# Shorter weight staging ring, deeper modulation ring, rescheduled modulation steps and reductions, and layer normalisation shared between two engines

A Trainium2 kernel in raw Bass, reviewed for correctness before it was run.

## The reference

~~~python
import math
import jax, jax.numpy as jnp
from jax import lax
import numpy as np
D_MODEL = 2048
BATCH = 1
SEQ = 256
DEPTH = 2
HEAD_DIM = 128
N_ATTN_HEADS = D_MODEL // (2 * HEAD_DIM)
N_CONV_GROUPS = D_MODEL // (2 * HEAD_DIM)
D_ATTN = N_ATTN_HEADS * HEAD_DIM
D_CONV = N_CONV_GROUPS * HEAD_DIM
D_MIX = D_ATTN + D_CONV
D_IN = 3 * D_ATTN + 3 * D_CONV
SPLIT_POINTS = (D_ATTN, 2 * D_ATTN, 3 * D_ATTN, 3 * D_ATTN + D_CONV, 3 * D_ATTN + 2 * D_CONV)
D_FF = 4 * D_MODEL
CONV_WIDTH = 3
DILATED_CONFIGS = ((128, 1), (512, 4), (2048, 16))
BAND_BLOCK = 128
ROPE_THETA = 10000.0
DEEPNORM_ALPHA = (2 * DEPTH) ** 0.25
DEEPNORM_BETA = (8 * DEPTH) ** -0.25
MOD_SCALE = 0.1
LN_EPS = 1e-5
RMS_EPS = 1e-6
NEG_INF = -1e30
kernel_name = "hymba_dilated_attn_shortconv_deepnorm_adaln"
def _layer_norm(x, g, b):
    xf = x.astype(jnp.float32)
    mu = jnp.mean(xf, axis=-1, keepdims=True)
    var = jnp.mean(jnp.square(xf - mu), axis=-1, keepdims=True)
    y = (xf - mu) * lax.rsqrt(var + LN_EPS) * g.astype(jnp.float32) + b.astype(jnp.float32)
    return y.astype(x.dtype)
def _group_rms_norm(x, g):
    b, s, d = x.shape
    xf = x.astype(jnp.float32).reshape(b, s, d // HEAD_DIM, HEAD_DIM)
    xf = xf * lax.rsqrt(jnp.mean(jnp.square(xf), axis=-1, keepdims=True) + RMS_EPS)
    return (xf.reshape(b, s, d) * g.astype(jnp.float32)).astype(x.dtype)
def _rotary(t):
    s, dh = t.shape[2], t.shape[3]
    inv_freq = ROPE_THETA ** (-jnp.arange(0, dh, 2, dtype=jnp.float32) / dh)
    ang = jnp.arange(s, dtype=jnp.float32)[:, None] * inv_freq[None, :]
    cos = jnp.concatenate([jnp.cos(ang), jnp.cos(ang)], axis=-1)
    sin = jnp.concatenate([jnp.sin(ang), jnp.sin(ang)], axis=-1)
    tf = t.astype(jnp.float32)
    t1, t2 = jnp.split(tf, 2, axis=-1)
    rot = jnp.concatenate([-t2, t1], axis=-1)
    return (tf * cos + rot * sin).astype(t.dtype)
def _dilated_branch(q, k, v, window, dilation):
    b, h, s, dh = q.shape
    span = window // dilation
    seg = s // dilation
    nblk = -(-seg // BAND_BLOCK)
    pad = nblk * BAND_BLOCK - seg
    def to_blocks(t):
        t = t.reshape(b, h, seg, dilation, dh).transpose(0, 1, 3, 2, 4)
        t = jnp.pad(t, ((0, 0), (0, 0), (0, 0), (0, pad), (0, 0)))
        return t.reshape(b, h, dilation, nblk, BAND_BLOCK, dh)
    def with_prev(t):
        prev = jnp.pad(t[:, :, :, :-1], ((0, 0), (0, 0), (0, 0), (1, 0), (0, 0), (0, 0)))
        return jnp.concatenate([prev, t], axis=4)
    qb = to_blocks(q)
    kk = with_prev(to_blocks(k))
    vv = with_prev(to_blocks(v))
    scores = jnp.einsum('bhrnqd,bhrnkd->bhrnqk', qb, kk,
                        preferred_element_type=jnp.float32) * (dh ** -0.5)
    qi = jnp.arange(BAND_BLOCK)[:, None]
    kj = jnp.arange(2 * BAND_BLOCK)[None, :]
    dist = BAND_BLOCK + qi - kj
    band = (dist >= 0) & (dist <= span)
    has_prev = (jnp.arange(nblk)[:, None, None] > 0) | (kj[None] >= BAND_BLOCK)
    valid = band[None] & has_prev
    scores = jnp.where(valid, scores, NEG_INF)
    lse = jax.nn.logsumexp(scores, axis=-1)
    probs = jnp.exp(scores - lse[..., None])
    out = jnp.einsum('bhrnqk,bhrnkd->bhrnqd', probs, vv.astype(jnp.float32))
    out = out.reshape(b, h, dilation, nblk * BAND_BLOCK, dh)[:, :, :, :seg]
    out = out.transpose(0, 1, 3, 2, 4).reshape(b, h, s, dh)
    lse = lse.reshape(b, h, dilation, nblk * BAND_BLOCK)[..., :seg]
    lse = lse.transpose(0, 1, 3, 2).reshape(b, h, s)
    return out, lse
def _dilated_mixture(q, k, v):
    outs, lses = [], []
    for window, dilation in DILATED_CONFIGS:
        o, l = _dilated_branch(q, k, v, window, dilation)
        outs.append(o)
        lses.append(l)
    weights = jax.nn.softmax(jnp.stack(lses, axis=0), axis=0)
    return jnp.sum(weights[..., None] * jnp.stack(outs, axis=0), axis=0)
def _causal_short_conv(h, w):
    s = h.shape[1]
    hp = jnp.pad(h, ((0, 0), (CONV_WIDTH - 1, 0), (0, 0)))
    return sum(w[i] * hp[:, i:i + s] for i in range(CONV_WIDTH))
def setup_inputs(seed: int = 0) -> dict:
    key = jax.random.key(seed)
    ks = jax.random.split(key, 16)
    f32 = jnp.float32
    col_scale = jnp.ones((D_IN,), f32).at[2 * D_ATTN:3 * D_ATTN].set(DEEPNORM_BETA)
    return {
        "x": jax.random.normal(ks[0], (BATCH, SEQ, D_MODEL), f32),
        "c": jax.random.normal(ks[1], (BATCH, D_MODEL), f32),
        "w_in": jax.random.normal(ks[2], (DEPTH, D_MODEL, D_IN), f32) * (D_MODEL ** -0.5) * col_scale,
        "conv_w": jax.random.normal(ks[3], (DEPTH, CONV_WIDTH, D_CONV), f32) * (CONV_WIDTH ** -0.5),
        "mix_norm_g": 1.0 + 0.02 * jax.random.normal(ks[4], (DEPTH, D_MIX), f32),
        "w_out": jax.random.normal(ks[5], (DEPTH, D_MIX, D_MODEL), f32) * (D_MIX ** -0.5) * DEEPNORM_BETA,
        "w_mod": jax.random.normal(ks[6], (DEPTH, D_MODEL, 6 * D_MODEL), f32) * (D_MODEL ** -0.5) * MOD_SCALE,
        "b_mod": 0.01 * jax.random.normal(ks[7], (DEPTH, 6 * D_MODEL), f32),
        "ln1_g": 1.0 + 0.02 * jax.random.normal(ks[8], (DEPTH, D_MODEL), f32),
        "ln1_b": 0.01 * jax.random.normal(ks[9], (DEPTH, D_MODEL), f32),
        "w_ff1": jax.random.normal(ks[10], (DEPTH, D_MODEL, D_FF), f32) * (D_MODEL ** -0.5) * DEEPNORM_BETA,
        "w_ff2": jax.random.normal(ks[11], (DEPTH, D_FF, D_MODEL), f32) * (D_FF ** -0.5) * DEEPNORM_BETA,
        "ln2_g": 1.0 + 0.02 * jax.random.normal(ks[12], (DEPTH, D_MODEL), f32),
        "ln2_b": 0.01 * jax.random.normal(ks[13], (DEPTH, D_MODEL), f32),
    }
def reference(x, c, w_in, conv_w, mix_norm_g, w_out, w_mod, b_mod,
              ln1_g, ln1_b, w_ff1, w_ff2, ln2_g, ln2_b):
    b, s, _ = x.shape
    cond = jax.nn.silu(c)
    def heads(t):
        return t.reshape(b, s, N_ATTN_HEADS, HEAD_DIM).transpose(0, 2, 1, 3)
    for l in range(DEPTH):
        mod = cond @ w_mod[l] + b_mod[l]
        sh1, sc1, g1, sh2, sc2, g2 = jnp.split(mod[:, None, :], 6, axis=-1)
        u = x * (1.0 + sc1) + sh1
        proj = u @ w_in[l]
        q, k, v, gate_b, gate_c, h_in = jnp.split(proj, SPLIT_POINTS, axis=-1)
        attn = _dilated_mixture(_rotary(heads(q)), _rotary(heads(k)), heads(v))
        attn = attn.transpose(0, 2, 1, 3).reshape(b, s, D_ATTN).astype(x.dtype)
        conv = gate_b * _causal_short_conv(gate_c * h_in, conv_w[l])
        mixed = _group_rms_norm(jnp.concatenate([attn, conv], axis=-1), mix_norm_g[l])
        x = _layer_norm(DEEPNORM_ALPHA * x + (1.0 + g1) * (mixed @ w_out[l]), ln1_g[l], ln1_b[l])
        u = x * (1.0 + sc2) + sh2
        ff = jnp.square(jax.nn.relu(u @ w_ff1[l])) @ w_ff2[l]
        x = _layer_norm(DEEPNORM_ALPHA * x + (1.0 + g2) * ff, ln2_g[l], ln2_b[l])
    return x
_drawn_inputs = setup_inputs
def setup_inputs(seed=0):
    import zlib
    import numpy as np
    out = dict(_drawn_inputs(seed))
    spreads = {}
    factors = {'mix_norm_g': 5.493, 'ln1_b': 3.199, 'ln2_b': 3.284}
    for name, (base, spread) in spreads.items():
        noise = np.random.default_rng([zlib.crc32(name.encode()), seed]).standard_normal(out[name].shape)
        drawn = base * np.exp(spread * noise) if base else spread * noise
        out[name] = __import__('jax').numpy.asarray(drawn.astype(out[name].dtype))
    for name, factor in factors.items():
        out[name] = (out[name] * factor).astype(out[name].dtype)
    return out
~~~

## The kernel before

This version passed the check below.

Parts that the change does not touch are left out, as marked.

~~~python
from contextlib import ExitStack
import numpy as np
import concourse.bass as bass
from concourse import mybir
F32 = mybir.dt.float32
F32R = mybir.dt.float32r
ALU = mybir.AluOpType
ACT = mybir.ActivationFunctionType
AX_X = mybir.AxisListType.X
P = 128
D = 2048
SEQ = 256
T = SEQ // P
DEPTH = 2
HEADS = 8
FF = 4 * D
LN_EPS, RMS_EPS, NEG_INF = 1e-5, 1e-6, -1e30
ALPHA = float((2 * DEPTH) ** 0.25)
SCALE = float(P) ** -0.5
KC = D // P
GK = 2
GROUPS = KC // GK
NCOL = 512
GW = GK * NCOL
AHEAD = 4
U_IN = (6 * D // 2) // NCOL
U_OUT = D // NCOL
U_MIX = U_IN + U_OUT
BLOCKS = FF // D
U_LAYER = U_MIX + 2 * BLOCKS * (D // NCOL)
SLAB = 1024
SC = SLAB // P
SLABS = DEPTH * 6 * D // SLAB
START_SLABS = 2 * D // SLAB
MIX_SLABS = 6
MIX_MOD_AT = (0, 1, 2, 4, 5, 6)
FF_MOD_AT = (1, 3, 4, 6)
SPLITS = 56
LOOP_H = (0, 2, 4, 6)
MOD_LAYER = MIX_SLABS + 8
HEAD_AT = [[20 + 24 * g + 2 * h for h in range(4)] for g in range(2)]
Q_AT = [10, 34]
K_AT = [18, 42]
O_AT = [35, 59]
Z_AT = [66, 90]
B_AT = [72, 96]
SSQ_AT = [74, 98]
R_AT = [76, 100]
RED_AT = [22, 43, 65, 86, 107]
GATE_AT = 54
def transpose_jobs():
    at, n = {}, 0
    def add(name, count):
        nonlocal n
        at[name] = n
        n += count
    for layer in range(DEPTH):
        modded = layer < DEPTH - 1
        if layer == 0:
            add("start", START_SLABS)
# ... lines 61 to 78 left out
def build(nc, x, cond_c, ln_cols, w_in, w_out, w_ff1, w_ff2, w_mod, b_mod, conv_w, mix_g, ln1_g, ln1_b,
          ln2_g, ln2_b, cos, sin, mask, ident, out):
    JOB = transpose_jobs()
    ctx = ExitStack()
    with ctx:
        def sb(name, shape, dt=F32):
            return ctx.enter_context(nc.sbuf_tensor(name, shape, dt))
        def sem(name):
            return ctx.enter_context(nc.semaphore(name))
        raw = sb("raw", [P, GROUPS, GW])
        w_hi = sb("w_hi", [P, AHEAD, GW], F32R)
        w_lo = sb("w_lo", [P, AHEAD, GW], F32R)
        u_hi = sb("u_hi", [P, KC, SEQ], F32R)
        u_lo = sb("u_lo", [P, KC, SEQ], F32R)
        m_hi = sb("m_hi", [P, KC, SEQ], F32R)
        m_lo = sb("m_lo", [P, KC, SEQ], F32R)
        xt = sb("xt", [P, T, D])
        gate = sb("gate", [P, D])
        mod_raw = sb("mod_raw", [P, 2, SLAB])
        mod_acc = sb("mod_acc", [P, 2, SLAB])
        Z = sb("Z", [P, 8200])
        start_raw = Z[:, 0:8 * SLAB].rearrange("p (s n) -> p s n", n=SLAB)
        utmp = Z[:, 0:1024].rearrange("p (s n) -> p s n", s=2)
        hid = Z[:, 1024:2048].rearrange("p (t n) -> p t n", t=T)
        lngb = Z[:, 4096:8192].rearrange("p (s a n) -> p s a n", s=4, a=2)
        acc = Z[:, 4096:8192].rearrange("p (t n) -> p t n", t=T)
        S = Z[:, 0:768].rearrange("p (s n) -> p s n", s=2)
        PT = Z[:, 768:1536].rearrange("p (s n) -> p s n", s=2)
        rtmp = Z[:, 1536:2048]
        A = Z[:, 2048:3072].rearrange("p (t n) -> p t n", t=T)
        B = Z[:, 3072:4096].rearrange("p (t n) -> p t n", t=T)
        V = Z[:, 4096:5120].rearrange("p (t n) -> p t n", t=T)
        KT = Z[:, 5120:6144].rearrange("p (h n) -> p h n", h=4)
        Y = KT
        ZT = Z[:, 6144:7176].rearrange("p (h n) -> p h n", h=4)
        QT = Z[:, 6144:7168].rearrange("p (h n) -> p h n", h=4)
        O = Z[:, 7176:8200].rearrange("p (t n) -> p t n", t=T)
# ... lines 116 to 142 left out
        rsum = sb("rsum", [P, 8])
        rinv = sb("rinv", [P, 8])
        ssq = sb("ssq", [P, 8])
        banks = [ctx.enter_context(nc.psum_tensor(f"bank{i}", [P, NCOL], F32)) for i in range(8)]
        pacc = [banks[0:2], banks[2:4]]
        tb = banks[4:6]
        sbank, obank = banks[6], banks[7]
        small_in = sem("small_in")
        x_in = sem("x_in")
        raw_in = [sem(f"raw_in{j}") for j in range(GROUPS)]
        start_in = [sem(f"start_in{j}") for j in range(8)]
        mod_in = [sem(f"mod_in{j}") for j in range(2)]
        gb_in = [sem(f"gb_in{j}") for j in range(4)]
        hi_ready = sem("hi_ready")
        lo_ready = sem("lo_ready")
        pair_used = sem("pair_used")
        mod_used = sem("mod_used")
        cond_exp = sem("cond_exp")
        cond_ready = sem("cond_ready")
        ones_ready = sem("ones_ready")
        acc_read = [sem(f"acc_read{i}") for i in range(2)]
# ... lines 164 to 173 left out
        rope_ready = sem("rope_ready")
        rinv_ready = sem("rinv_ready")
        o_ready = sem("o_ready")
        var_ready = sem("var_ready")
        sd_ready = sem("sd_ready")
        sq_ready = sem("sq_ready")
        rms_ready = sem("rms_ready")
        norm_ready = sem("norm_ready")
        xhat_ready = sem("xhat_ready")
        x_ready = sem("x_ready")
        hid_ready = sem("hid_ready")
        acc_zero = sem("acc_zero")
        act_step = sem("act_step")
        dve_step = sem("dve_step")
        stored = sem("stored")
        block = ctx.enter_context(nc.Block())
        def norm_index(fill):
            return 6 * ((fill - 1) // 2) + (4 if fill % 2 else 5)
        def at(b, per, const):
# ... lines 193 to 195 left out
        @block.sync
        def _(sp):
            small = [(idn[:], ident), (cs[:], cos), (sn[:], sin), (msk[:], mask), (mod_b[:], b_mod),
                     (mixg[:], mix_g), (cw[:], conv_w), (cc_in[:], cond_c), (lnc[:], ln_cols)]
            for dst, src in small:
                sp.dma_start(dst, src).then_inc(small_in, 16)
            sp.dma_start(xt[:], x.rearrange("(t p) n -> p t n", p=P)).then_inc(x_in, 16)
            sp.wait_ge(mod_used, 44)
            def load(weights, row, unit, j, free=True):
                if free:
                    sp.wait_ge(lo_ready, 8 * (unit - 1) + j + 1)
                sp.dma_start(raw[:, j:j + 1, :],
                             weights[bass.ds(row, 1), :, :].rearrange("a p n -> p a n")).then_inc(raw_in[j], 16)
            for layer in range(DEPTH):
                base = U_LAYER * layer
                if layer == 0:
                    for j in range(GROUPS):
                        load(w_in, j, 0, j, free=False)
                first = 1 if layer == 0 else 0
                with sp.Fori(first, U_IN) as u:
                    for j in range(GROUPS):
                        load(w_in, (u + layer * U_IN) * GROUPS + j, u + base, j)
                with sp.Fori(0, U_OUT) as u:
                    for j in range(GROUPS):
                        load(w_out, (u + layer * U_OUT) * GROUPS + j, u + (base + U_IN), j)
                with sp.Fori(0, BLOCKS) as b:
                    for half, weights in enumerate((w_ff1, w_ff2)):
# ... lines 223 to 226 left out
            for s in range(4):
                sp.wait_ge(x_ready, 4 * (2 * DEPTH - 1) + s + 1)
                sp.dma_start(out.rearrange("(t p) n -> p t n", p=P)[:, :, s * NCOL:(s + 1) * NCOL],
                             xt[:, :, s * NCOL:(s + 1) * NCOL]).then_inc(stored, 16)
            sp.wait_ge(stored, 16 * 4)
        @block.gpsimd
        def _(pool):
            def chunk(row):
                return w_mod[bass.ds(row, 1), :, :].rearrange("a p n -> p a n")
            for k in range(8):
                pool.dma_start(start_raw[:, k:k + 1, :], chunk(k)).then_inc(start_in[k], 16)
            with pool.Fori(1, 2 * START_SLABS) as r:
                for k in range(8):
                    pool.wait_ge(mod_used, 8 * r + (k - 7))
                    pool.dma_start(start_raw[:, k:k + 1, :], chunk(r * 8 + k)).then_inc(start_in[k], 16)
            first = START_SLABS * KC
            for k in range(2):
                pool.dma_start(mod_raw[:, k:k + 1, :], chunk(first + k)).then_inc(mod_in[k], 16)
            with pool.Fori(1, (SLABS - START_SLABS) * KC // 2) as r:
                for k in range(2):
                    pool.wait_ge(mod_used, 2 * r + (first + k - 1))
                    pool.dma_start(mod_raw[:, k:k + 1, :], chunk(r * 2 + (first + k))).then_inc(mod_in[k], 16)
        @block.scalar
        def _(act):
            step = [0]
            def sync(ins):
                ins.then_inc(act_step, 1)
                step[0] += 1
                act.wait_ge(act_step, step[0])
            def prepare(unit, j, first=False):
                act.wait_ge(raw_in[j], 16 * (unit + 1))
                if not first:
                    act.wait_ge(pair_used, 8 * unit + (j - AHEAD + 1))
                nc.scalar.activation(w_hi[:, j % AHEAD, :], raw[:, j, :], ACT.Copy).then_inc(hi_ready, 1)
            def ahead(unit, j):
                prepare(unit + (j + AHEAD) // GROUPS, (j + AHEAD) % GROUPS)
            def split(n, slot, job, bank, dst, chunk, affine=None):
                wait_job(act, job)
                if affine is None:
                    act.wait_ge(split_ready, n - 1)
                    nc.scalar.activation(utmp[:, slot, :], tb[bank][:], ACT.Copy).then_inc(t_read[bank], 1)
                else:
                    if not (isinstance(n, int) and n < 2):
# ... lines 270 to 275 left out
                    ins.then_inc(t_read[bank], 1)
            def split_high(read, slot, bank, dst, chunk):
                act.wait_ge(t_read[bank], read)
                nc.scalar.activation(dst[:, chunk:chunk + 2, :], utmp[:, slot, :], ACT.Copy).then_inc(split_hi, 1)
            def fill_job(fill, i):
                job = JOB[("fill", fill)] + i
# ... lines 282 to 285 left out
            def load_gb(fill):
                g, b = (ln1_g, ln1_b) if fill % 2 else (ln2_g, ln2_b)
                layer = (fill - 1) // 2
                for s in range(4):
                    for a, src in enumerate((g, b)):
                        act.dma_start(lngb[:, s, a, :], src[layer:layer + 1, s * NCOL:(s + 1) * NCOL]
                                      .to_broadcast([P, NCOL])).then_inc(gb_in[s], 16)
            def normalise(fill, s):
                if s == 0:
                    act.wait_ge(norm_ready, fill + 1)
                for t in range(T):
                    sl = xt[:, t, s * NCOL:(s + 1) * NCOL]
                    nc.scalar.activation(sl, sl, ACT.Identity, bias=nmu[:, t:t + 1],
                                         scale=rst[:, t:t + 1]).then_inc(xhat_ready, 1)
            def deviation(n):
                act.wait_ge(var_ready, n + 1)
                nc.scalar.activation(sd[:], ve[:], ACT.Sqrt).then_inc(sd_ready, 1)
            def fill_unit(fill, unit, side):
                if fill:
                    deviation(norm_index(fill))
                    normalise(fill, 0)
                    normalise(fill, 1)
                if fill == 0:
                    act.wait_ge(norm_ready, 1)
                fill_job(fill, 0)
                fill_job(fill, 1)
# ... lines 312 to 323 left out
            def relu_square(b, u0):
                par = u0 % 2
                act.wait_ge(pair_used, at(b, 64, 8 * u0 + 8))
                for t in range(T):
                    ins = nc.scalar.activation(hid[:, t, :], pacc[par][t][:], ACT.Relu)
                ins.then_inc(acc_read[par], 1)
                act.wait_ge(acc_read[par], at(b, 4, u0 // 2 + 1))
                nc.scalar.activation(hid[:], hid[:], ACT.Square).then_inc(hid_ready, 1)
            def mixer(layer):
                base = U_LAYER * layer
                def side(u, j):
                    p = 8 * u + j
                    for g in range(2):
                        for name, at, dst in (("q", Q_AT[g], QT), ("k", K_AT[g], KT)):
                            if p == at:
                                for i in range(2):
                                    job = JOB[(name, layer, g)] + i
                                    wait_job(act, job)
                                    nc.scalar.activation(dst[:, 2 * i:2 * i + 2, :], tb[job % 2][:],
                                                         ACT.Copy).then_inc(t_read[job % 2], 1)
                        if p == 8 * (3 * g + 2) + 7:
                            act.wait_ge(pair_used, 8 * (base + u + 1))
# ... lines 346 to 348 left out
                        for h in range(4):
# ... lines 350 to 358 left out
                            if p == start + 3:
                                job = JOB[("p", layer, 4 * g + h)]
                                wait_job(act, job)
                                nc.scalar.activation(PT[:, h % 2, :], tb[job % 2][:, 0:3 * P],
                                                     ACT.Copy).then_inc(t_read[job % 2], 1)
                            if p == start + 5:
                                act.wait_ge(o_done, 10 * layer + 4 * g + h + 1)
# ... lines 366 to 370 left out
                                nc.scalar.activation(O[:, :, h * P:(h + 1) * P],
                                                     obank[:, 0:T * P].rearrange("p (t n) -> p t n", t=T),
                                                     ACT.Copy).then_inc(o_read, 1)
                        if p == HEAD_AT[g][3] + 6:
                            deviation(6 * layer + g)
# ... lines 376 to 388 left out
                        if p == Z_AT[g]:
                            for i in range(2):
                                job = JOB[("z", layer, g)] + i
                                wait_job(act, job)
                                nc.scalar.activation(ZT[:, 2 * i:2 * i + 2, 2:2 + SEQ],
                                                     tb[job % 2][:].rearrange("p (c n) -> p c n", c=2),
                                                     ACT.Copy).then_inc(t_read[job % 2], 1)
                        if p == 8 * (3 * g + 8) + 7:
                            act.wait_ge(pair_used, 8 * (base + u + 1))
# ... lines 398 to 407 left out
                        if p == R_AT[g]:
                            for i in range(2):
# ... lines 410 to 412 left out
                                nc.scalar.activation(m_hi[:, c:c + 2, :], Y[:, 2 * i:2 * i + 2, :],
                                                     ACT.Copy).then_inc(split_hi, 1)
                    if p == GATE_AT:
                        gate_rows(JOB[("gate", layer, 0)])
# ... lines 417 to 426 left out
            def gate_rows(job0):
                for i in range(4):
                    job = job0 + i
                    wait_job(act, job)
                    nc.scalar.activation(gate[:, i * NCOL:(i + 1) * NCOL], tb[job % 2][:],
                                         ACT.Identity, bias=1.0).then_inc(t_read[job % 2], 1)
            def hidden(layer, b, s, block_no, job0):
                per = 8 + 2 * (layer < DEPTH - 1)
# ... lines 435 to 439 left out
            def mlp(layer):
                base = U_LAYER * layer + U_MIX
                def after_up(j):
                    if j == 7:
                        relu_square(None, base)
                        act.wait_ge(x_ready, 4 * (2 * layer + 1))
                        for t in range(T):
                            nc.scalar.activation(acc[:, t, :], zero[:].to_broadcast([P, D]),
                                                 ACT.Copy).then_inc(acc_zero, 1)
                fill_unit(2 * layer + 1, base, after_up)
                with act.Fori(0, BLOCKS - 1) as b:
# ... lines 451 to 474 left out
            act.wait_ge(ones_ready, 3)
            nc.scalar.activation(cc_e[:], cc_in[:], ACT.Exp, scale=-1.0).then_inc(cond_exp, 1)
            nc.scalar.activation(nsn[:], sn[:], ACT.Copy, scale=-1.0).then_inc(cond_exp, 1)
            for j in range(AHEAD):
                prepare(0, j, first=True)
# ... lines 480 to 486 left out
        @block.vector
        def _(dve):
            step = [0]
            def sync(ins):
                ins.then_inc(dve_step, 1)
                step[0] += 1
                dve.wait_ge(dve_step, step[0])
            def prepare(unit, j):
                dve.wait_ge(hi_ready, 8 * unit + (j + 1))
                nc.vector.tensor_tensor(w_lo[:, j % AHEAD, :], raw[:, j, :], w_hi[:, j % AHEAD, :].bitcast(F32),
                                        ALU.subtract).then_inc(lo_ready, 1)
            def ahead(unit, j):
                prepare(unit + (j + AHEAD) // GROUPS, (j + AHEAD) % GROUPS)
            def mod_step(n, k, par, src, arrived, count):
                dve.wait_ge(arrived, count[1])
                a = mod_acc[:, par, :]
                if k == 0:
                    ins = nc.vector.tensor_scalar(a, src, cond[:, 0:1], None, ALU.mult)
                else:
                    dve.wait_ge(mod_used, count[0])
                    ins = nc.vector.scalar_tensor_tensor(out=a, in0=src, scalar=cond[:, k:k + 1], in1=a,
                                                         op0=ALU.mult, op1=ALU.add)
                ins.then_inc(mod_used, 1)
            def mod_next(q, loop=None):
                k, par = q % KC, q // KC % 2
                first = START_SLABS * KC
                if loop is None:
                    count = (first + q, 16 * (q // 2 + 1))
                else:
                    count = (loop * 32 + (first + q), loop * 256 + 16 * (q // 2 + 1))
                mod_step(None, k, par, mod_raw[:, q % 2, :], mod_in[q % 2], count)
            def reduced(n, job, bank, loop_n=None):
                wait_job(dve, job)
                if loop_n is None:
                    cols = slice(n * SC, (n + 1) * SC)
                    o, b = mod_col[:, cols], mod_b[:, cols]
                else:
                    o, b = mod_col[:, bass.ds(loop_n, SC)], mod_b[:, bass.ds(loop_n, SC)]
                nc.vector.tensor_tensor(o, tb[bank][:, 0:SC], b, ALU.add).then_inc(t_read[bank], 1)
            def split_low(n, src, hi, lo, chunk):
                dve.wait_ge(split_hi, n + 1)
                nc.vector.tensor_tensor(lo[:, chunk:chunk + 2, :], src, hi[:, chunk:chunk + 2, :].bitcast(F32),
                                        ALU.subtract).then_inc(split_ready, 1)
            def utmp_pair(slot):
                return utmp[:, slot, :].rearrange("p (c n) -> p c n", c=2)
            def fill_low(fill, i):
# ... lines 533 to 543 left out
            def statistics(fill, slab=None):
                for t in range(T):
                    ins = nc.vector.bn_aggr(mv[:, t, :], stats[:, t, :, :])
                sync(ins)
                nc.vector.tensor_scalar(ve[:, 0:T], mv[:, :, 1], LN_EPS, None, ALU.add).then_inc(var_ready, 1)
                if slab is not None:
                    reduced(slab[0], slab[1], slab[1] % 2)
# ... lines 551 to 554 left out
                nc.vector.scalar_tensor_tensor(out=nmu[:], in0=mv[:, :, 0], scalar=-1.0, in1=rst[:, 0:T],
                                               op0=ALU.mult, op1=ALU.mult).then_inc(norm_ready, 1)
            def modulation(fill):
                shift = (6 * (fill // 2) + 3 * (fill % 2)) * KC
                sh, scale = mod_col[:, shift:shift + KC], mod_col[:, shift + KC:shift + 2 * KC]
                if fill == 0:
                    nc.vector.tensor_scalar(u_scale[:], scale, 1.0, None, ALU.add)
                    return nc.vector.tensor_copy(u_shift[:], sh)
                col = (4 * ((fill - 1) // 2) + 2 * ((fill - 1) % 2)) * KC
                g, b = lnc[:, col:col + KC], lnc[:, col + KC:col + 2 * KC]
                nc.vector.scalar_tensor_tensor(out=u_scale[:], in0=scale, scalar=1.0, in1=g, op0=ALU.add, op1=ALU.mult)
                sync(nc.vector.scalar_tensor_tensor(out=u_shift[:], in0=scale, scalar=1.0, in1=b,
                                                    op0=ALU.add, op1=ALU.mult))
                sync(nc.vector.tensor_tensor(u_shift[:], u_shift[:], sh, ALU.add))
            def gain(fill, s):
                dve.wait_ge(gb_in[s], 32 * fill)
                if fill < 2 * DEPTH:
                    wait_job(dve, JOB[("fill", fill)] + 2 * s + 1)
                dve.wait_ge(xhat_ready, 8 * (fill - 1) + 2 * (s + 1))
                sl = slice(s * NCOL, (s + 1) * NCOL)
                for t in range(T):
                    ins = nc.vector.tensor_tensor(xt[:, t, sl], xt[:, t, sl], lngb[:, s, 0, :], ALU.mult)
                sync(ins)
                for t in range(T):
                    ins = nc.vector.tensor_tensor(xt[:, t, sl], xt[:, t, sl], lngb[:, s, 1, :], ALU.add)
                ins.then_inc(x_ready, 1)
            def fill_unit(fill, unit, side, slab=None):
                if fill:
                    statistics(fill, slab)
                for i in range(4):
                    fill_low(fill, i)
                for j in range(GROUPS):
                    ahead(unit, j)
                    if j in (1, 4):
                        fill_low(fill, 4 if j == 1 else 6)
                        fill_low(fill, 5 if j == 1 else 7)
                    if fill and j in (2, 3, 5, 6):
                        gain(fill, (2, 3, 5, 6).index(j))
                    side(j)
            def residual(unit, par, s, alpha):
                dve.wait_ge(pair_used, 8 * unit + 8)
                sl = slice(s * NCOL, (s + 1) * NCOL)
                for t in range(T):
# ... lines 598 to 600 left out
                for t in range(T):
                    ins = nc.vector.scalar_tensor_tensor(out=xt[:, t, sl], in0=xt[:, t, sl], scalar=alpha,
                                                         in1=pacc[par][t][:], op0=ALU.mult, op1=ALU.add)
                ins.then_inc(acc_read[par], 1)
                dve.wait_ge(acc_read[par], unit // 2 + 1)
                for t in range(T):
                    ins = nc.vector.bn_stats(stats[:, t, s, :], xt[:, t, sl])
                sync(ins)
            def mixer(layer):
                base = U_LAYER * layer
                def side(u, j):
                    p = 8 * u + j
                    if j in MIX_MOD_AT:
                        q = 6 * u + MIX_MOD_AT.index(j)
                        mod_next(q + (layer * MOD_LAYER * KC))
                    for i, at in enumerate(RED_AT):
                        if p == at:
                            n = START_SLABS + layer * MOD_LAYER + i
                            job = JOB[("red", layer, i)]
                            reduced(n, job, job % 2)
                    for g in range(2):
                        for which in range(2):
                            if p == 8 * (3 * g + which) + 7:
                                rotate(u)
# ... lines 625 to 634 left out
                        if p == HEAD_AT[g][3] + 5:
                            dve.wait_ge(o_read, 8 * layer + 4 * g + 4)
                            nc.vector.tensor_scalar(ve[:], ssq[:], 1.0 / P, RMS_EPS, ALU.mult,
                                                    ALU.add).then_inc(var_ready, 1)
                        if p == HEAD_AT[g][3] + 6:
                            sync(root(6 * layer + g, 8))
                            sync(nc.vector.tensor_tensor(rst[:], rst[:], rinv[:], ALU.mult))
                            o8 = Z[:, 7176:8200].rearrange("p (i n) -> p i n", n=P)
                            nc.vector.tensor_tensor(o8, o8, rst[:].rearrange("p (i o) -> p i o", o=1).to_broadcast([P, 8, P]),
                                                    ALU.mult).then_inc(o_ready, 1)
                        if p == O_AT[g]:
                            for i in range(2):
# ... lines 647 to 657 left out
                        if p == B_AT[g]:
                            for i in range(2):
                                job = JOB[("b", layer, g)] + i
                                wait_job(dve, job)
                                nc.vector.tensor_tensor(Y[:, 2 * i:2 * i + 2, :],
                                                        tb[job % 2][:].rearrange("p (c n) -> p c n", c=2),
                                                        Y[:, 2 * i:2 * i + 2, :], ALU.mult).then_inc(t_read[job % 2], 1)
                        if p == SSQ_AT[g]:
                            dve.wait_ge(o_done, 10 * layer + 8 + g + 1)
                            nc.vector.tensor_scalar(ve[:], obank[:, 0:8], 1.0 / P, RMS_EPS, ALU.mult,
                                                    ALU.add).then_inc(var_ready, 1)
                            root(6 * layer + 2 + g, 8).then_inc(rms_ready, 1)
                        if p == R_AT[g]:
# ... lines 671 to 742 left out
            def mlp(layer):
# ... lines 744 to 751 left out
                with dve.Fori(0, BLOCKS - 1) as b:
                    q = 0
                    for v in range(8):
# ... lines 755 to 768 left out
                        if 3 <= v < 7:
                            par = (v + 1) % 2
                            s = v - 3
                            sl = slice(s * NCOL, (s + 1) * NCOL)
                            dve.wait_ge(pair_used, 8 * unit + 8)
                            if v == 3:
                                dve.wait_ge(acc_zero, T * (layer + 1))
                            for t in range(T):
                                ins = nc.vector.tensor_tensor(acc[:, t, sl], pacc[par][t][:], acc[:, t, sl], ALU.add)
                            ins.then_inc(acc_read[par], 1)
                last = base + 8 * (BLOCKS - 1) + 1
                final = layer == DEPTH - 1
# ... lines 781 to 821 left out
            sync(nc.vector.reciprocal(cc_e[:], cc_e[:]))
            nc.vector.tensor_tensor(cond[:], cc_in[:], cc_e[:], ALU.mult).then_inc(cond_ready, 1)
            dve.wait_ge(cond_ready, 1)
            for n in range(START_SLABS):
# ... lines 826 to 834 left out
            for b in range(2):
                dve.wait_ge(t_read[b], START_SLABS // 2)
            modulation(0).then_inc(norm_ready, 1)
            for j in range(AHEAD):
                prepare(0, j)
            for layer in range(DEPTH):
                mixer(layer)
                mlp(layer)
            statistics(2 * DEPTH)
            for s in range(4):
                gain(2 * DEPTH, s)
        @block.tensor
        def _(pe):
            def begin_job(job, bank=None, reads=None):
                bank = job % 2 if bank is None else bank
                if reads is None:
                    reads = job // 2
                    if reads < 1:
                        return tb[bank]
                pe.wait_ge(t_read[bank], reads)
                return tb[bank]
            def unit_groups(b, u0, hi, lo, operand=None, side=None):
                par = u0 % 2
                unit = at(b, 8, u0)
                for j in range(GROUPS):
                    if j == 0 and u0 >= 2:
                        pe.wait_ge(acc_read[par], at(b, 4, u0 // 2))
                    if operand is not None:
                        pe.wait_ge(split_ready, operand + (j + 1))
                    pe.wait_ge(lo_ready, 8 * unit + (j + 1))
                    for kk in range(GK):
                        k = GK * j + kk
# ... lines 867 to 875 left out
                    if side is not None:
                        side(j)
            def reduce_slab(par, job, bank=None, reads=None, steps=None):
                b = begin_job(job, bank, reads)
                pe.wait_ge(mod_used, steps)
                for c in range(SC):
                    ins = nc.tensor.matmul(b[:, c:c + 1], mod_acc[:, par, c * P:(c + 1) * P], ones[:, 0:1],
                                           start=True, stop=True)
                ins.then_inc(t_done, 1)
            def gate_rows(part, job0, after):
                pe.wait_ge(t_read[after % 2], after // 2 + 1)
                for i in range(4):
                    b = begin_job(job0 + i)
# ... lines 889 to 892 left out
                    ins.then_inc(t_done, 1)
            def turn(job, src, bank=None, reads=None):
                b = begin_job(job, bank, reads)
                for c in range(2):
                    for t in range(T):
                        ins = nc.tensor.transpose(b[:, c * SEQ + t * P:c * SEQ + (t + 1) * P], src(c, t), idn[:])
                ins.then_inc(t_done, 1)
            def fill_slice(fill, s):
                if fill:
                    pe.wait_ge(xhat_ready, 8 * (fill - 1) + 2 * (s + 1))
                for i in range(2):
                    c0 = 4 * s + 2 * i
                    turn(JOB[("fill", fill)] + 2 * s + i,
                         lambda c, t: xt[:, t, (c0 + c) * P:(c0 + c + 1) * P])
            def fill_unit(fill, unit, side):
                fill_slice(fill, 0)
                fill_slice(fill, 1)
                def both(j):
                    if j in (1, 3):
# ... lines 912 to 914 left out
            def mixer(layer):
                base = U_LAYER * layer
                def side(u, j):
# ... lines 918 to 925 left out
                    for g in range(2):
                        if p in (Q_AT[g], K_AT[g]):
                            name, which = ("q", 0) if p == Q_AT[g] else ("k", 1)
                            pe.wait_ge(rope_ready, 4 * layer + 2 * g + which + 1)
                            for i in range(2):
                                turn(JOB[(name, layer, g)] + i,
                                     lambda c, t: A[:, t, (2 * i + c) * P:(2 * i + c + 1) * P])
                        for h in range(4):
                            head = 8 * layer + 4 * g + h
                            start = HEAD_AT[g][h]
                            if p == start:
                                if h == 0:
                                    for i in range(2):
                                        job = JOB[("k", layer, g)] + i
                                        pe.wait_ge(t_read[job % 2], job // 2 + 1)
                                if head:
                                    pe.wait_ge(s_read, head)
                                nc.tensor.matmul(sbank[:, 0:P], QT[:, h, 0:P], KT[:, h, 0:P], start=True, stop=True)
                                nc.tensor.matmul(sbank[:, P:3 * P], QT[:, h, P:2 * P], KT[:, h, 0:2 * P],
                                                 start=True, stop=True).then_inc(s_done, 1)
                            if p == start + 3:
                                pe.wait_ge(exp_ready, head + 1)
                                b = begin_job(JOB[("p", layer, 4 * g + h)])
                                for i in range(3):
# ... lines 950 to 952 left out
                            if p == start + 5:
                                job = JOB[("p", layer, 4 * g + h)]
                                pe.wait_ge(t_read[job % 2], job // 2 + 1)
                                if h == 0:
                                    v = base + 3 * g + 2
                                    pe.wait_ge(acc_read[v % 2], v // 2 + 1)
                                if head:
                                    pe.wait_ge(o_read, head)
                                if layer and head == 8 * layer:
                                    pe.wait_ge(rms_ready, 2 * layer)
                                col = slice(h * P, (h + 1) * P)
                                nc.tensor.matmul(obank[:, 0:P], PT[:, h % 2, 0:P], V[:, 0, col], start=True, stop=True)
                                nc.tensor.matmul(obank[:, P:2 * P], PT[:, h % 2, P:2 * P], V[:, 0, col],
                                                 start=True, stop=False)
                                nc.tensor.matmul(obank[:, P:2 * P], PT[:, h % 2, 2 * P:3 * P], V[:, 1, col],
                                                 start=False, stop=True).then_inc(o_done, 1)
                        if p == O_AT[g]:
                            pe.wait_ge(o_ready, 2 * layer + g + 1)
                            for i in range(2):
                                turn(JOB[("o", layer, g)] + i,
                                     lambda c, t: O[:, t, (2 * i + c) * P:(2 * i + c + 1) * P])
                        if p == Z_AT[g]:
                            h_unit = base + 3 * g + 7
                            pe.wait_ge(acc_read[h_unit % 2], h_unit // 2 + 1)
                            for i in range(2):
                                turn(JOB[("z", layer, g)] + i,
                                     lambda c, t: A[:, t, (2 * i + c) * P:(2 * i + c + 1) * P])
                        if p == B_AT[g]:
                            b_unit = base + 3 * g + 8
                            pe.wait_ge(acc_read[b_unit % 2], b_unit // 2 + 1)
                            for i in range(2):
                                turn(JOB[("b", layer, g)] + i,
                                     lambda c, t: B[:, t, (2 * i + c) * P:(2 * i + c + 1) * P])
                        if p == SSQ_AT[g]:
                            pe.wait_ge(sq_ready, 2 * layer + g + 1)
                            if g == 0:
                                pe.wait_ge(o_read, 8 * layer + 8)
                            else:
                                pe.wait_ge(rms_ready, 2 * layer + 1)
                            for t in range(T):
                                for c in range(4):
# ... lines 994 to 1086 left out
def kernel(x, c, w_in, conv_w, mix_norm_g, w_out, w_mod, b_mod, ln1_g, ln1_b, w_ff1, w_ff2, ln2_g, ln2_b):
# ... lines 1088 to 1112 left out
    for name, a in arrays.items():
        a = np.ascontiguousarray(a)
        feed[f"{name}_dram"] = a
        args.append(nc.dram_tensor(f"{name}_dram", a.shape, mybir.dt.from_np(a.dtype), kind="ExternalInput").ap())
    args.append(nc.dram_tensor("out_dram", (SEQ, D), F32, kind="ExternalOutput").ap())
# ... lines 1118 to 1121 left out
~~~

## The change

The change halves the weight staging buffer from eight slots to four and spends part of the space on a four-slot ring for the modulation weights. It moves the mixer's modulation steps out of its first unit, spreads them over units 1 to 15, and derives the reduction points from that schedule. It also splits the layer normalisation: the Scalar engine normalises token tile 0 and the Vector engine tile 1, with one semaphore each, to shorten the serial stretch before the transposes.

~~~diff
--- before.py
+++ after.py
@@ -22,8 +22,10 @@
 GROUPS = KC // GK
 NCOL = 512
 GW = GK * NCOL
 AHEAD = 4
+RAW = 4
+MODS = 4
 U_IN = (6 * D // 2) // NCOL
 U_OUT = D // NCOL
 U_MIX = U_IN + U_OUT
 BLOCKS = FF // D
@@ -32,9 +34,10 @@
 SC = SLAB // P
 SLABS = DEPTH * 6 * D // SLAB
 START_SLABS = 2 * D // SLAB
 MIX_SLABS = 6
-MIX_MOD_AT = (0, 1, 2, 4, 5, 6)
+MIX_MOD_AT = [8 * u + j for u in range(1, 16) for j in range(7)
+              if j != 3 or u >= 9][:MIX_SLABS * KC]
 FF_MOD_AT = (1, 3, 4, 6)
 SPLITS = 56
 LOOP_H = (0, 2, 4, 6)
 MOD_LAYER = MIX_SLABS + 8
@@ -45,10 +48,14 @@
 Z_AT = [66, 90]
 B_AT = [72, 96]
 SSQ_AT = [74, 98]
 R_AT = [76, 100]
-RED_AT = [22, 43, 65, 86, 107]
 GATE_AT = 54
+TAKEN = {Q_AT[g] for g in range(2)} | {K_AT[g] for g in range(2)} | {O_AT[g] for g in range(2)} \
+    | {HEAD_AT[g][h] + 3 for g in range(2) for h in range(4)} \
+    | {Z_AT[g] for g in range(2)} | {B_AT[g] for g in range(2)} | {R_AT[g] for g in range(2)} | {GATE_AT}
+RED_AT = [min(p for p in range(MIX_MOD_AT[KC * (i + 1) - 1] + 2, 8 * U_MIX) if p not in TAKEN)
+          for i in range(MIX_SLABS - 1)]
 def transpose_jobs():
     at, n = {}, 0
     def add(name, count):
         nonlocal n
@@ -84,18 +91,18 @@
         def sb(name, shape, dt=F32):
             return ctx.enter_context(nc.sbuf_tensor(name, shape, dt))
         def sem(name):
             return ctx.enter_context(nc.semaphore(name))
-        raw = sb("raw", [P, GROUPS, GW])
+        raw = sb("raw", [P, RAW, GW])
         w_hi = sb("w_hi", [P, AHEAD, GW], F32R)
         w_lo = sb("w_lo", [P, AHEAD, GW], F32R)
         u_hi = sb("u_hi", [P, KC, SEQ], F32R)
         u_lo = sb("u_lo", [P, KC, SEQ], F32R)
         m_hi = sb("m_hi", [P, KC, SEQ], F32R)
         m_lo = sb("m_lo", [P, KC, SEQ], F32R)
         xt = sb("xt", [P, T, D])
         gate = sb("gate", [P, D])
-        mod_raw = sb("mod_raw", [P, 2, SLAB])
+        mod_raw = sb("mod_raw", [P, MODS, SLAB])
         mod_acc = sb("mod_acc", [P, 2, SLAB])
         Z = sb("Z", [P, 8200])
         start_raw = Z[:, 0:8 * SLAB].rearrange("p (s n) -> p s n", n=SLAB)
         utmp = Z[:, 0:1024].rearrange("p (s n) -> p s n", s=2)
@@ -148,11 +155,11 @@
         tb = banks[4:6]
         sbank, obank = banks[6], banks[7]
         small_in = sem("small_in")
         x_in = sem("x_in")
-        raw_in = [sem(f"raw_in{j}") for j in range(GROUPS)]
+        raw_in = [sem(f"raw_in{j}") for j in range(RAW)]
         start_in = [sem(f"start_in{j}") for j in range(8)]
-        mod_in = [sem(f"mod_in{j}") for j in range(2)]
+        mod_in = [sem(f"mod_in{j}") for j in range(MODS)]
         gb_in = [sem(f"gb_in{j}") for j in range(4)]
         hi_ready = sem("hi_ready")
         lo_ready = sem("lo_ready")
         pair_used = sem("pair_used")
@@ -179,8 +186,9 @@
         sq_ready = sem("sq_ready")
         rms_ready = sem("rms_ready")
         norm_ready = sem("norm_ready")
         xhat_ready = sem("xhat_ready")
+        xhat1_ready = sem("xhat1_ready")
         x_ready = sem("x_ready")
         hid_ready = sem("hid_ready")
         acc_zero = sem("acc_zero")
         act_step = sem("act_step")
@@ -201,17 +209,18 @@
                 sp.dma_start(dst, src).then_inc(small_in, 16)
             sp.dma_start(xt[:], x.rearrange("(t p) n -> p t n", p=P)).then_inc(x_in, 16)
             sp.wait_ge(mod_used, 44)
             def load(weights, row, unit, j, free=True):
+                slot = j % RAW
                 if free:
-                    sp.wait_ge(lo_ready, 8 * (unit - 1) + j + 1)
-                sp.dma_start(raw[:, j:j + 1, :],
-                             weights[bass.ds(row, 1), :, :].rearrange("a p n -> p a n")).then_inc(raw_in[j], 16)
+                    sp.wait_ge(lo_ready, 8 * unit + (j - RAW + 1))
+                sp.dma_start(raw[:, slot:slot + 1, :],
+                             weights[bass.ds(row, 1), :, :].rearrange("a p n -> p a n")).then_inc(raw_in[slot], 16)
             for layer in range(DEPTH):
                 base = U_LAYER * layer
                 if layer == 0:
                     for j in range(GROUPS):
-                        load(w_in, j, 0, j, free=False)
+                        load(w_in, j, 0, j, free=j >= RAW)
                 first = 1 if layer == 0 else 0
                 with sp.Fori(first, U_IN) as u:
                     for j in range(GROUPS):
                         load(w_in, (u + layer * U_IN) * GROUPS + j, u + base, j)
@@ -239,26 +248,26 @@
                 for k in range(8):
                     pool.wait_ge(mod_used, 8 * r + (k - 7))
                     pool.dma_start(start_raw[:, k:k + 1, :], chunk(r * 8 + k)).then_inc(start_in[k], 16)
             first = START_SLABS * KC
-            for k in range(2):
+            for k in range(MODS):
                 pool.dma_start(mod_raw[:, k:k + 1, :], chunk(first + k)).then_inc(mod_in[k], 16)
-            with pool.Fori(1, (SLABS - START_SLABS) * KC // 2) as r:
-                for k in range(2):
-                    pool.wait_ge(mod_used, 2 * r + (first + k - 1))
-                    pool.dma_start(mod_raw[:, k:k + 1, :], chunk(r * 2 + (first + k))).then_inc(mod_in[k], 16)
+            with pool.Fori(1, (SLABS - START_SLABS) * KC // MODS) as r:
+                for k in range(MODS):
+                    pool.wait_ge(mod_used, MODS * r + (first + k - MODS + 1))
+                    pool.dma_start(mod_raw[:, k:k + 1, :], chunk(r * MODS + (first + k))).then_inc(mod_in[k], 16)
         @block.scalar
         def _(act):
             step = [0]
             def sync(ins):
                 ins.then_inc(act_step, 1)
                 step[0] += 1
                 act.wait_ge(act_step, step[0])
             def prepare(unit, j, first=False):
-                act.wait_ge(raw_in[j], 16 * (unit + 1))
+                act.wait_ge(raw_in[j % RAW], unit * (16 * GROUPS // RAW) + 16 * (j // RAW + 1))
                 if not first:
                     act.wait_ge(pair_used, 8 * unit + (j - AHEAD + 1))
-                nc.scalar.activation(w_hi[:, j % AHEAD, :], raw[:, j, :], ACT.Copy).then_inc(hi_ready, 1)
+                nc.scalar.activation(w_hi[:, j % AHEAD, :], raw[:, j % RAW, :], ACT.Copy).then_inc(hi_ready, 1)
             def ahead(unit, j):
                 prepare(unit + (j + AHEAD) // GROUPS, (j + AHEAD) % GROUPS)
             def split(n, slot, job, bank, dst, chunk, affine=None):
                 wait_job(act, job)
@@ -292,12 +301,10 @@
                                       .to_broadcast([P, NCOL])).then_inc(gb_in[s], 16)
             def normalise(fill, s):
                 if s == 0:
                     act.wait_ge(norm_ready, fill + 1)
-                for t in range(T):
-                    sl = xt[:, t, s * NCOL:(s + 1) * NCOL]
-                    nc.scalar.activation(sl, sl, ACT.Identity, bias=nmu[:, t:t + 1],
-                                         scale=rst[:, t:t + 1]).then_inc(xhat_ready, 1)
+                sl = xt[:, 0, s * NCOL:(s + 1) * NCOL]
+                nc.scalar.activation(sl, sl, ACT.Identity, bias=nmu[:, 0:1], scale=rst[:, 0:1]).then_inc(xhat_ready, 1)
             def deviation(n):
                 act.wait_ge(var_ready, n + 1)
                 nc.scalar.activation(sd[:], ve[:], ACT.Sqrt).then_inc(sd_ready, 1)
             def fill_unit(fill, unit, side):
@@ -492,9 +499,9 @@
                 step[0] += 1
                 dve.wait_ge(dve_step, step[0])
             def prepare(unit, j):
                 dve.wait_ge(hi_ready, 8 * unit + (j + 1))
-                nc.vector.tensor_tensor(w_lo[:, j % AHEAD, :], raw[:, j, :], w_hi[:, j % AHEAD, :].bitcast(F32),
+                nc.vector.tensor_tensor(w_lo[:, j % AHEAD, :], raw[:, j % RAW, :], w_hi[:, j % AHEAD, :].bitcast(F32),
                                         ALU.subtract).then_inc(lo_ready, 1)
             def ahead(unit, j):
                 prepare(unit + (j + AHEAD) // GROUPS, (j + AHEAD) % GROUPS)
             def mod_step(n, k, par, src, arrived, count):
@@ -510,12 +517,12 @@
             def mod_next(q, loop=None):
                 k, par = q % KC, q // KC % 2
                 first = START_SLABS * KC
                 if loop is None:
-                    count = (first + q, 16 * (q // 2 + 1))
+                    count = (first + q, 16 * (q // MODS + 1))
                 else:
-                    count = (loop * 32 + (first + q), loop * 256 + 16 * (q // 2 + 1))
-                mod_step(None, k, par, mod_raw[:, q % 2, :], mod_in[q % 2], count)
+                    count = (loop * 32 + (first + q), loop * (16 * 32 // MODS) + 16 * (q // MODS + 1))
+                mod_step(None, k, par, mod_raw[:, q % MODS, :], mod_in[q % MODS], count)
             def reduced(n, job, bank, loop_n=None):
                 wait_job(dve, job)
                 if loop_n is None:
                     cols = slice(n * SC, (n + 1) * SC)
@@ -565,13 +572,17 @@
                 nc.vector.scalar_tensor_tensor(out=u_scale[:], in0=scale, scalar=1.0, in1=g, op0=ALU.add, op1=ALU.mult)
                 sync(nc.vector.scalar_tensor_tensor(out=u_shift[:], in0=scale, scalar=1.0, in1=b,
                                                     op0=ALU.add, op1=ALU.mult))
                 sync(nc.vector.tensor_tensor(u_shift[:], u_shift[:], sh, ALU.add))
+            def normalise(s):
+                sl = xt[:, 1, s * NCOL:(s + 1) * NCOL]
+                nc.vector.tensor_scalar(sl, sl, rst[:, 1:2], nmu[:, 1:2], ALU.mult, ALU.add).then_inc(xhat1_ready, 1)
             def gain(fill, s):
                 dve.wait_ge(gb_in[s], 32 * fill)
                 if fill < 2 * DEPTH:
                     wait_job(dve, JOB[("fill", fill)] + 2 * s + 1)
-                dve.wait_ge(xhat_ready, 8 * (fill - 1) + 2 * (s + 1))
+                dve.wait_ge(xhat_ready, 4 * (fill - 1) + s + 1)
+                dve.wait_ge(xhat1_ready, 4 * (fill - 1) + s + 1)
                 sl = slice(s * NCOL, (s + 1) * NCOL)
                 for t in range(T):
                     ins = nc.vector.tensor_tensor(xt[:, t, sl], xt[:, t, sl], lngb[:, s, 0, :], ALU.mult)
                 sync(ins)
@@ -580,8 +591,11 @@
                 ins.then_inc(x_ready, 1)
             def fill_unit(fill, unit, side, slab=None):
                 if fill:
                     statistics(fill, slab)
+                    dve.wait_ge(norm_ready, fill + 1)
+                    for s in range(4):
+                        normalise(s)
                 for i in range(4):
                     fill_low(fill, i)
                 for j in range(GROUPS):
                     ahead(unit, j)
@@ -609,11 +623,10 @@
             def mixer(layer):
                 base = U_LAYER * layer
                 def side(u, j):
                     p = 8 * u + j
-                    if j in MIX_MOD_AT:
-                        q = 6 * u + MIX_MOD_AT.index(j)
-                        mod_next(q + (layer * MOD_LAYER * KC))
+                    if p in MIX_MOD_AT:
+                        mod_next(MIX_MOD_AT.index(p) + layer * MOD_LAYER * KC)
                     for i, at in enumerate(RED_AT):
                         if p == at:
                             n = START_SLABS + layer * MOD_LAYER + i
                             job = JOB[("red", layer, i)]
@@ -840,9 +853,11 @@
             for layer in range(DEPTH):
                 mixer(layer)
                 mlp(layer)
             statistics(2 * DEPTH)
+            dve.wait_ge(norm_ready, 2 * DEPTH + 1)
             for s in range(4):
+                normalise(s)
                 gain(2 * DEPTH, s)
         @block.tensor
         def _(pe):
             def begin_job(job, bank=None, reads=None):
@@ -898,9 +913,10 @@
                         ins = nc.tensor.transpose(b[:, c * SEQ + t * P:c * SEQ + (t + 1) * P], src(c, t), idn[:])
                 ins.then_inc(t_done, 1)
             def fill_slice(fill, s):
                 if fill:
-                    pe.wait_ge(xhat_ready, 8 * (fill - 1) + 2 * (s + 1))
+                    pe.wait_ge(xhat_ready, 4 * (fill - 1) + s + 1)
+                    pe.wait_ge(xhat1_ready, 4 * (fill - 1) + s + 1)
                 for i in range(2):
                     c0 = 4 * s + 2 * i
                     turn(JOB[("fill", fill)] + 2 * s + i,
                          lambda c, t: xt[:, t, (c0 + c) * P:(c0 + c + 1) * P])
~~~

## The check

The check is the build for the chip, then a run in the instruction-level simulator with its race detector on. The run must end, and the outputs must be finite and agree with the reference within bounds. The ways it can end:

A. it passes
B. a data race: two accesses to the same memory (SBUF, PSUM or DRAM) that nothing orders, a PSUM bank conflict among them
C. a semaphore race: a wait that different increments can meet, or an increment or clear that is not ordered with a wait and can change what the wait sees
D. deadlock or hang: instructions wait on each other for ever, whether the build finds the cycle, the simulator stops, or the run times out
E. NaN or inf turns up in an output or on the way
F. wrong values: finite, but they differ from the reference by more than the check allows
G. a read of memory that was never written or still holds another tile's data, or an access out of bounds
H. the build refuses the kernel: no space, an operand or instruction that the hardware rules do not allow, or a check of the builder such as low-precision accumulation
I. the chip stops the program with an error

## The review, before the run

**Weight ring.** Number the loads n = 8·unit + j.
- Load n overwrites load n−4. SP waits `lo_ready >= 8 * unit + (j - RAW + 1)` = n−3, the count reached once the low part of n−4 is made. That implies the Scalar copy of the slot is done too, through `hi_ready`.
- Each slot gets two loads per unit. `unit * (16 * GROUPS // RAW) + 16 * (j // RAW + 1)` is 32·unit + 16 or + 32, which is exact.
- Only one DMA per slot semaphore is in flight, because the next is issued after the consumer's wait.
- In unit 0, loads 0 to 3 are free and 4 to 7 wait for `lo_ready` 1 to 4, which the initial `prepare(0, j)` calls supply.
- There is no cycle: load p+4 needs the low part of pair p, which DVE makes in `ahead` at p−4.
- Peak `raw_in` is 96·32 = 3072; `mod_in` already reached 2560 before.

**Modulation ring.** There are 320 chunks in four slots, so 80 rounds.
- Chunk q = 4r+k waits `mod_used >= 64 + q − 3`, so chunk q−4 has been consumed.
- The loop form adds 128 per 32 chunks, which is 8 per slot. 32 and 14·16 are both multiples of 4, so slots stay aligned.

**Schedule.** Units 1 to 8 give 6 steps each (48). Units 9 to 15 give 49, cut to 48. The total is 96 and the last step is at p = 125, before the mixer ends at 127.
- Slabs 0 to 4 end at 28, 49, 70, 89 and 107. `RED_AT` becomes 30, 52, 73, 91 and 109, with 51 and 72 skipped as taken. No position ties with another transpose job.
- `mod_acc` reuse: slabs 2 to 5 start at 50, 72, 90 and 108. The reductions of slabs 0 to 3 are read by DVE at 30, 52, 73 and 91, so every overwrite follows PE's read.
- In layer 0 the gate at 54 needs slabs 0 and 1. The second reduction is now only two positions earlier, but PE waits on `t_read[after % 2]` and DVE does that read at 52.
- Bank reuse in layer 0, assuming jobs are numbered by position: red0 becomes job 20 and waits for job 18, which ACT reads at 27. red1 becomes job 30 and waits for job 28, read at 49. red2 follows the DVE reads at 72, and red3 the ACT reads at 90. Each wait looks back to earlier positions.
- A hazard that might have leaned on an old reduction wait: `A` is rewritten near 87, after the Z transposes at 66. DVE's waits at 72 and 73 still cover it.

**Normalisation.** ACT now gives 4 `xhat_ready` per fill and DVE 4 `xhat1_ready`.
- `fill_slice` and `gain` both wait for 4·(fill−1)+s+1 on each.
- DVE reads `rst` and `nmu` after `wait_ge(norm_ready, fill + 1)`. `modulation(0)` supplies the first count and each `statistics` one more; the final value 2·DEPTH+1 = 5 matches.
- DVE normalises all four slices before `fill_low`, so PE's transposes and ACT's splits cannot be stuck behind it.
- The two engines write different token tiles. `bn_stats` has been synchronised before the in-place write, and `gain` waits on `xhat1_ready` before reading the result. It also waits for the transposes before overwriting.
- `tensor_scalar` with multiply then add, with fp32 `[P, 1]` scalars, computes the same affine as Identity with scale and bias, up to rounding.

**Space and build.** `raw` saves 16 KiB per partition and `mod_raw` adds 8 KiB. The semaphore count falls by one. The module-level names are defined before use.

**Least trusted place.** The body of `transpose_jobs` is not shown. red0 moves from before the first four `p` jobs to after them, and red2 from before Z to after B. A fixed job order would make `t_done` waits refer to the wrong job. The `TAKEN` exclusion only makes sense if jobs are sorted by position. An unshown wait on `xhat_ready` with the old scale of eight would hang; the two natural consumers, `gain` and `fill_slice`, are both updated.

Chances: A 86%, B 4%, C 1%, D 5%, E 0.5%, F 2%, G 0.5%, H 0.9%, I 0.1%.

Forecast: A

## The result

The version passed the check.

## An earlier try

An earlier version of this change failed with a data race:

~~~text
PsumBankConflict: PSUM bank conflict (core 0): Activation READ(bank5) and the earlier PE WRITE(bank5) both use PSUM bank 5, partitions 0-31, and nothing orders them: the earlier instruction is PE instruction #799 and engine Activation is only synchronized with PE instructions through #796. Two engines may not access one 2048-byte PSUM bank within the same 32-partition quadrant at the same time, reads included and whether or not their bytes overlap (here partitions 0-127 on PE and 0-127 on Activation): the bank is one single-ported RAM per partition and the hardware does not arbitrate. On trn2 the NEFF runs to completion and NRT reports TRAINIUM_NC_ERROR_TYPE_PSUM_COLLISION (NRT_EXEC_COMPLETED_WITH_ERR, code 1004), a colliding read can return corrupted data and a colliding Activation or DVE write is mostly dropped; measured for every pairing of a PE write, an Activation read or write and a DVE read or write in one block, clean across quadrants and across banks. Order the two with a semaphore wait, or put them on different banks. (neuron-cc's scheduler fences such pairs, in a pass concourse does not run; Tile serializes the accesses to each PSUM bank.)
[cut]
~~~

From that version to this one:

~~~diff
--- before.py
+++ after.py
@@ -29,33 +29,38 @@
 U_OUT = D // NCOL
 U_MIX = U_IN + U_OUT
 BLOCKS = FF // D
 U_LAYER = U_MIX + 2 * BLOCKS * (D // NCOL)
 SLAB = 1024
 SC = SLAB // P
 SLABS = DEPTH * 6 * D // SLAB
 START_SLABS = 2 * D // SLAB
 MIX_SLABS = 6
-MIX_MOD_AT = [8 * u + j for u in range(1, 16) for j in range(7) if j != 3 or u >= 9]
+MIX_MOD_AT = [8 * u + j for u in range(1, 16) for j in range(7)
+              if j != 3 or u >= 9][:MIX_SLABS * KC]
 FF_MOD_AT = (1, 3, 4, 6)
 SPLITS = 56
 LOOP_H = (0, 2, 4, 6)
 MOD_LAYER = MIX_SLABS + 8
 HEAD_AT = [[20 + 24 * g + 2 * h for h in range(4)] for g in range(2)]
 Q_AT = [10, 34]
 K_AT = [18, 42]
 O_AT = [35, 59]
 Z_AT = [66, 90]
 B_AT = [72, 96]
 SSQ_AT = [74, 98]
 R_AT = [76, 100]
-RED_AT = [MIX_MOD_AT[KC * (i + 1) - 1] + 2 for i in range(MIX_SLABS - 1)]
 GATE_AT = 54
+TAKEN = {Q_AT[g] for g in range(2)} | {K_AT[g] for g in range(2)} | {O_AT[g] for g in range(2)} \
+    | {HEAD_AT[g][h] + 3 for g in range(2) for h in range(4)} \
+    | {Z_AT[g] for g in range(2)} | {B_AT[g] for g in range(2)} | {R_AT[g] for g in range(2)} | {GATE_AT}
+RED_AT = [min(p for p in range(MIX_MOD_AT[KC * (i + 1) - 1] + 2, 8 * U_MIX) if p not in TAKEN)
+          for i in range(MIX_SLABS - 1)]
 def transpose_jobs():
     at, n = {}, 0
     def add(name, count):
         nonlocal n
         at[name] = n
         n += count
     for layer in range(DEPTH):
         modded = layer < DEPTH - 1
         if layer == 0:
~~~

## Which parts matter

Each of these was run through the same check:

- the change without its part at lines 257 to 496 (from `act.wait_ge(raw_in[j], 16 * (unit + 1))`) of the kernel before: was refused by the build ("IndexError: list index out of range /   line 431, in mixer: fill_unit(2 * layer, base, lambda j: side(0, j)) /   line 326, in fill_unit: ahead(unit, j)")
- the change without its part at lines 584 to 902 (from `for i in range(4):`) of the kernel before: deadlocked ("DeadlockException: Deadlock detected! / simulate(): machine quiescent with 53 timeline(s) still parked — deadlock: /   core 0 I-15936: parked on SemWait { wait: SyncWait { sync_type: semaphore, id: 123, ant_name: Some("lo_ready"), wait_mode: sem_ge_reg, wait_value: None, wait_reg: Some("SP_tmp_119") }, receive_overhead_ns: 0 }")

## Why

The change keeps its producer and consumer pairs aligned, and the place that an earlier try got wrong is the points where the reductions now fall.

**Reduction points.** The modulation slabs end at p = 28, 49, 70, 89 and 107, so adding 2 gives 30, 51, 72, 91 and 109.
- 51 is also `HEAD_AT[1][2] + 3`, where head h = 2 of group 1 transposes its probabilities. 72 is `B_AT[0]`. The filter `if p not in TAKEN` moves these two to 52 and 73, so no reduction shares a position with another job on the two transpose banks.
- The earlier try used `MIX_MOD_AT[KC * (i + 1) - 1] + 2` unfiltered and failed with a PSUM bank conflict: an Activation read of bank 5 against a PE write, Activation being "only synchronized with PE instructions through #796" while the write was #799.
- The tie at 51 fits best. There Activation reads the head's bank, while at 72 both jobs are read by the Vector engine. In the printed code, head h = 1's output matmuls stand just before head h = 2's transposes. The last of them raises `o_done`, which Activation waits for. The three transposes then fit #797 to #799, if only tensor instructions are numbered.
- Each consumer appears to wait for a count of finished jobs. If a job's number and PE's code order disagree at a tie, the other job's increment can satisfy that wait. This mechanism is inferred; the conflict is what the tool reported.

**Step count.** The schedule without `[:MIX_SLABS * KC]` has 48 + 49 = 97 entries. In layer 0 the last, at p = 126, would take a chunk belonging to the next stage and put `mod_used` one ahead. In layer 1 it would ask for chunk 96 + 224 = 320 when the chunks are 0 to 319, so its wait for `mod_in[0]` to reach 1296 could not be met by 80 loads (1280). That slip was in the earlier try too, but it touches no PSUM, so it does not explain the reported conflict. Its own effect is not run.

**Consumers of the schedule.** `MIX_MOD_AT` now holds positions from 8 upward, so the old test `if j in MIX_MOD_AT` (j at most 7) would never hold. The run without the Vector and PE part deadlocked, with SP parked on `lo_ready`.
- The first slab's sixteen Vector steps belong before p = 30, where both engines meet the first reduction.
- PE waits at `pe.wait_ge(mod_used, steps)` for steps never made, and the Vector engine waits in `reduced` for PE's job. `lo_ready` then stops. This chain is inferred.
- Later, that variant also lacked the increments `gain` needs on `xhat1_ready`.

**Weight ring.** Load n reuses the slot of load n − 4 and waits for `8 * unit + (j - RAW + 1)` = n − 3 low parts. The Scalar engine waits for `unit * (16 * GROUPS // RAW) + 16 * (j // RAW + 1)`, exact for two loads per slot and unit. With the old consumers, `raw_in[j]` at j = 4 indexes a list of four, and the build stopped with "IndexError: list index out of range". A wait one too low would let a DMA overwrite a slot still being read (not run).

**Modulation ring.** `MODS * r + (first + k - MODS + 1)` requires chunk q − 4 to have been consumed. The loop form adds 128 per 32 chunks, eight loads per slot.

**Normalisation.** The engines write different token tiles. Both `gain` and `fill_slice` wait for `4 * (fill - 1) + s + 1` on each semaphore. The Vector engine waits on `norm_ready`, which it raised itself, before using `nmu` as a scalar. This matters because, as the Trainium skill's "VectorE: DVE Perf Modes" says, an unsynchronised same-engine read of a per-partition scalar just written comes back stale. Dropping that wait is not run.

No run isolates the filter from the truncation, or either ring depth from the rest.

## On a chip

The pass shows ordering and values in the simulator; nothing above ran on a chip, so speed there is open. By the Trainium skill's "ScalarE: Activation LUTs", the Scalar engine applies scale and bias with a single rounding; the Vector engine's multiply then add has no such statement, so whether the two token tiles round alike on silicon is not settled. By "SBUF — State Buffer", a Vector operation in a two-port mode blocks GpSimd's descriptor writing, so the new fp32 `tensor_scalar` may delay the modulation loads.

## The review in hindsight

The forecast was right. The deciding step was working out the reduction points as 30, 52, 73, 91 and 109 and noting "with 51 and 72 skipped as taken. No position ties with another transpose job." The earlier try, which kept 51 and 72, failed with a bank conflict, so that step sits on the part that mattered.

The review also named the job numbering as its least trusted place and said the exclusion "only makes sense if jobs are sorted by position". The conflict fits that reading. The ring arithmetic and the halved `xhat_ready` counts hold, and the runs with a part left out confirm that the consumers must change together with the rings and the schedule.

One gap is small. It saw the list of 49 "cut to 48" but did not say what a 97th step would do: in layer 0 an extra `mod_used` increment and a chunk taken from the next stage, in layer 1 a wait for a chunk that is never loaded. It also did not spell out that a tie can show up as a PSUM conflict, saying only that a fixed job order would make `t_done` waits "refer to the wrong job".

## What to carry to other kernels

When a schedule of positions is moved or computed, list the new positions and check them against every other user of the same PSUM banks; two jobs at one position can let a counting wait be met by the wrong one. When a list changes meaning or a ring changes depth, find every membership test, index and wait target that uses it, because one left behind can stop the build, deadlock, or let data be overwritten too early. Where one engine writes a scalar and then uses it, keep a semaphore wait between the two.
